# A change to a kernel

A Trainium2 kernel in raw Bass. Each change is traced through the code before it is run; then its result is given, and at the end why.

## The inputs

From the reference program:

~~~python
D_MODEL = 1024
BATCH = 1
SEQ = 256
DEPTH = 2
HEAD_DIM = 64
SWA_Q_HEADS = 8
SWA_KV_HEADS = 2
SWA_G = SWA_Q_HEADS // SWA_KV_HEADS
DSA_Q_HEADS = 8
DSA_KV_HEADS = 1
DSA_G = DSA_Q_HEADS // DSA_KV_HEADS
IDX_HEADS = 8
IDX_DIM = 32
TOPK_MAX = 256
WINDOW = 128
BLOCK = 128
ROPE_THETA = 10000.0
PLE_DIM = 256
MIX_WIDTH = (SWA_Q_HEADS + DSA_Q_HEADS) * HEAD_DIM
D_FF = -(-(8 * D_MODEL) // (3 * 256)) * 256
DN_ALPHA = (2 * DEPTH) ** 0.25
DN_BETA = (8 * DEPTH) ** -0.25
LN_EPS = 1e-5
NEG = -1e30
IN_SIZES = (SWA_Q_HEADS * HEAD_DIM, SWA_KV_HEADS * HEAD_DIM, SWA_KV_HEADS * HEAD_DIM,
            DSA_Q_HEADS * HEAD_DIM, DSA_KV_HEADS * HEAD_DIM, DSA_KV_HEADS * HEAD_DIM,
            IDX_HEADS * IDX_DIM, IDX_DIM, IDX_HEADS)
IN_COLS = sum(IN_SIZES)
MEM_LEN = 256
MLA_HEADS = 8
MLA_NOPE = 64
MLA_ROPE = 32
MLA_V = 64
MLA_Q_RANK = 384
MLA_KV_RANK = 256
ROPE_BASE = 10000.0
NSA_HEADS = 8
NSA_KV_HEADS = 2
NSA_GROUP = NSA_HEADS // NSA_KV_HEADS
NSA_DH = 64
def setup_inputs(seed=0):
    out = dict(first_inputs(seed))
    for name, value in second_inputs(seed + 1).items():
        if name != "x":
            out[name + "_2"] = value
    return out
def setup_inputs(seed=0):
    import zlib
    import numpy as np
    out = dict(_drawn_inputs(seed))
    spreads = {}
    factors = {'attn_sinks': 8.0,
     'idx_k_g': 7.342,
     'idx_k_b': 8.0,
     'ln_in_g_2': 2.711,
     'ln_mem_g_2': 8.0,
     'ln_mem_b_2': 5.586,
     'mla_cq_g_2': 8.0,
     'mla_ckv_g_2': 8.0,
     'nsa_pe_k_2': 8.0,
     'nsa_w1_k_2': 3.11,
     'nsa_b1_k_2': 8.0,
     'nsa_w2_k_2': 3.294,
     'nsa_pe_v_2': 8.0,
     'nsa_b1_v_2': 8.0,
     'ffn_conv_b_2': 6.466}
    for name, (base, spread) in spreads.items():
        noise = np.random.default_rng([zlib.crc32(name.encode()), seed]).standard_normal(out[name].shape)
        drawn = base * np.exp(spread * noise) if base else spread * noise
        out[name] = __import__('jax').numpy.asarray(drawn.astype(out[name].dtype))
    for name, factor in factors.items():
        out[name] = (out[name] * factor).astype(out[name].dtype)
    return out
~~~

## The kernel

This version passes the check below. Parts that the changes do not touch are left out, as marked.

~~~python
from contextlib import ExitStack
import math
import numpy as np
import concourse.bass as bass
from concourse import mybir
F32 = mybir.dt.float32
F32R = mybir.dt.float32r
I32 = mybir.dt.int32
ALU = mybir.AluOpType
ACT = mybir.ActivationFunctionType
AX = mybir.AxisListType
P = 128
S = 256
NT = S // P
D = 1024
KD = D // P
L = 2
TC = 256
FF = 2816
FS = FF // TC
# ... lines 21 to 36 left out
NC = 15
# ... lines 38 to 41 left out
NL = 5
# ... lines 43 to 72 left out
    tiles = []
# ... lines 74 to 100 left out
            tiles.append(((2, "kv", lm, k), rows(w["xa_wkv_2"][lm])[:, :, k * TC:(k + 1) * TC]))
    for l in range(L):
        tiles.append(((1, "pp", l, 0), rows(w["w_pp"][l])))
# ... lines 104 to 114 left out
        tiles.append(((2, "w1", l, 0), rows(w["nsa_w1_k_2"][l])))
        tiles.append(((2, "w1", l, 1), rows(w["nsa_w1_v_2"][l])))
# ... lines 117 to 124 left out
def plan_extra(ti):
    extra = {}
# ... lines 127 to 155 left out
def build(nc, w, c, out):
    tiles, ti, geo = plan_tiles(w)
    extra = plan_extra(ti)
    n_tiles = len(tiles)
# ... lines 160 to 166 stand in the diff
        here = [e for e in extra if extra[e] == i]
        split_order += here + [i] if here and tiles[here[0]][0][1] == "in" else [i] + here
    rank = {i: q for q, i in enumerate(split_order)}
    load_order = []
    for i in range(n_tiles):
        load_order += [e for e in extra if extra[e] == i and tiles[e][0][1] == "in"]
        if i not in extra or tiles[i][0][1] != "in":
            load_order.append(i)
    def raw_room(i):
        return ring[seq[i] - NL] + 1 if seq[i] >= NL else 0
# ... lines 177 to 188 left out
    with ExitStack() as ctx:
        def sb(name, shape, dt=F32):
            return ctx.enter_context(nc.sbuf_tensor(name, [P] + shape, dt))
        def sem(name):
            return ctx.enter_context(nc.semaphore(name))
        with nc.sbuf_tensor("raw", [P, NL, 2048], F32) as raw:
# ... lines 195 to 197 left out
        xtok = sb("xtok", [NT, D])
        with nc.sbuf_tensor("sy", [P, 2, 2048], F32) as sy:
# ... lines 200 to 206 left out
        with nc.sbuf_tensor("r3r", [P, 4096], F32R) as r3r:
            pass
        r3 = sb("r3", [4096])
        rt = sb("rt", [2048])
        pt = sb("pt", [4, 512])
        plo = sb("plo", [512], F32R)
        with nc.sbuf_tensor("cblocks", [P, 2560], F32) as cblocks:
            pass
        rr = sb("rr", [2560], F32R)
# ... lines 216 to 240 left out
        memT = sb("memT", [KD, S])
        xraw = sb("xraw", [2048])
# ... lines 243 to 259 left out
        psw = ctx.enter_context(nc.psum_tensor("psw", [P, 4, 512], F32))
# ... lines 261 to 263 left out
        mem_turned = sem("mem_turned")
        mem_ready = sem("mem_ready")
        hi_ready = sem("hi_ready")
        lo_ready = sem("lo_ready")
        tile_done = sem("tile_done")
        ident_loaded = sem("ident_loaded")
        angles_loaded = sem("angles_loaded")
        consts_loaded = sem("consts_loaded")
        params_loaded = sem("params_loaded")
        x_loaded = [sem(f"x_loaded{t}") for t in range(NT)]
# ... lines 274 to 277 left out
        angles_ready = sem("angles_ready")
        sines_ready = sem("sines_ready")
# ... lines 280 to 283 left out
        x_ready = sem("x_ready")
        act_turned = sem("act_turned")
# ... lines 286 to 292 stand in the diff
        proj_ready = sem("proj_ready")
# ... lines 294 to 298 left out
        heads_turned = sem("heads_turned")
        heads_ready = sem("heads_ready")
# ... lines 301 to 317 left out
        mem_loaded = sem("mem_loaded")
# ... lines 319 to 358 left out
        prow = r3[:, 0:5 * P].rearrange("p (j c) -> p j c", j=5)
# ... lines 360 to 366 stand in the diff
        proj1 = r1[:, 0:NT * IN1].rearrange("p (t c) -> p t c", t=NT)
        roped = r2[:, 0:NT * 13 * P].rearrange("p (t c) -> p t c", t=NT)
        headT = r3[:, 0:13 * S].rearrange("p (b s) -> p b s", b=13)
# ... lines 370 to 377 stand in the diff
        def hidden(s):
# ... lines 379 to 383 left out
        ctmp = r3[:, 0:5 * S].rearrange("p (k s) -> p k s", k=5)
        mqT = r3[:, 0:H * S].rearrange("p (h s) -> p h s", h=H)
        mkT = r3[:, H * S:2 * H * S].rearrange("p (h s) -> p h s", h=H)
        nsaT = gb[:].rearrange("p a b -> p (a b)")[:, 0:6 * S].rearrange("p (b s) -> p b s", b=6)
        cT_hi = rr[:, 0:5 * S].rearrange("p (k s) -> p k s", k=5)
# ... lines 389 to 413 left out
        def tile_view(buf, i):
            return tile_flat(buf, i).rearrange("p (k c) -> p k c", k=tiles[i][1].shape[1])
        def loaded(i):
            if i in extra:
                return extra_loaded, 16 * (extra_use[i] + 1)
            return tile_loaded[seq[i] % NL], 16 * (seq[i] // NL + 1)
        def bank2(ps, b):
            return ps[:, b, :].rearrange("p (t c) -> p t c", t=2)
        def token_bank(g, t):
            return psw[:, 2 * t + g % 2, :]
        def turned_bank(t, b):
            return psa[:, 2 * t + b, :].rearrange("p (k s) -> p k s", k=4)
# ... lines 426 to 471 left out
        angle_dmas = [(inv[:], c["inv"])]
# ... lines 473 to 492 left out
        for l in range(L):
# ... lines 494 to 496 left out
            for i, kv in enumerate("kv"):
                add_param(0, b1_row(l, i), w[f"nsa_b1_{kv}_2"][l])
                add_param(0, pe_row(l, i), w[f"nsa_pe_{kv}_2"][l].rearrange("c d -> (c d)"))
# ... lines 500 to 503 left out
        n_const_dmas, n_param_dmas = len(const_dmas), len(param_dmas)
# ... lines 505 to 510 stand in the diff
                if x["place"] is gb2:
                    sp.wait_ge(x_ready, XR * (norms[(1, "1", 1)]["n"] + 1))
                elif x["n"]:
                    sp.wait_ge(x_ready, XR * max(z["n"] + 1 for z in norms.values() if z["place"] is gb and z["n"] < x["n"]))
                sp.dma_start(x["place"][:, 0, :], x["g"].partition_broadcast(P)).then_inc(gb_loaded, 16)
                sp.dma_start(x["place"][:, 1, :], x["b"].partition_broadcast(P)).then_inc(gb_loaded, 16)
            small = [(dst, src, consts_loaded) for dst, src in const_dmas]
            small += [(dst, src, params_loaded) for dst, src in param_dmas]
            for i in load_order:
                key = tiles[i][0]
                if key[1] == "xq" and key[3] == 2:
                    sp.wait_ge(pv_done, 2 * (unit0(2, key[2]) + 6))
                    for stored_half in kv_stored:
                        sp.wait_ge(stored_half, 16 * (8 + 4 * (key[2] + 1)))
                    load_gb(gb_before[i])
                elif key[1] == "xo" and key[3] == 0:
                    l = key[2]
                    mine = kv_halves[16 * l:16 * (l + 1)]
                    sp.dma_start(xkT, mine[0:8].rearrange("n p s -> p n s")).then_inc(kv_loaded, 16)
                    for t in range(NT):
                        sp.dma_start(xvt[:, t, :].rearrange("p (k c) -> p k c", k=4),
# ... lines 532 to 539 stand in the diff
                    sp.wait_ge(hid_ready, FS + 5)
                    sp.dma_start(rt[:], c["alibi"]).then_inc(alibi_loaded, 16)
                if key[1] == "pp":
                    if key[2] >= 1:
                        sp.wait_ge(x_ready, XR * (norms[(1, "1", key[2] - 1)]["n"] + 1))
                    sp.dma_start(ptok, w["p"][key[2], 0].rearrange("(t p) d -> p t d", p=P)).then_inc(p_loaded, 16)
                sp.dma_start(tile_view("raw", i), tiles[i][1]).then_inc(loaded(i)[0], 16)
                if i == 4:
                    for t in range(NT):
                        sp.dma_start(memory[:, t, :], w["mem_2"][0, t * P:(t + 1) * P, :]).then_inc(mem_loaded, 16)
# ... lines 550 to 561 stand in the diff
                    small = small[8:]
            sp.wait_ge(stored, 16 * NT)
            for stored_half in kv_stored:
                sp.wait_ge(stored_half, 16 * 8 * L)
        @block.tensor
        def _(pe):
            def take(key):
                pe.wait_ge(lo_ready, rank[ti[key]] + 1)
                return tile_view("hi", ti[key]), tile_view("lo", ti[key])
            def product(o, lh, ll, rh, rl, first, last):
                pe.matmul(o, lh, rh, start=first, stop=False)
                pe.matmul(o, lh, rl, start=False, stop=False)
                return pe.matmul(o, ll, rh, start=False, stop=last)
# ... lines 575 to 583 left out
            def token_stage(block, name, l, n, ready, head, tail, free=lambda g, t: None, before={}):
                for q, t in passes(n, head, tail):
# ... lines 586 to 589 left out
                    wh, wl = take(key)
# ... lines 591 to 593 left out
                    tok = slice(t * P, (t + 1) * P)
# ... lines 595 to 599 left out
                    if t == 1:
                        ins.then_inc(tile_done, 1)
                    elif whole:
                        ins.then_inc(part_done, 1)
            def latent_products(key, outs, ah, al):
                wh, wl = take(key)
                kt = wh.shape[1]
                for t in range(NT):
                    for k in range(kt):
                        tok = slice(t * P, (t + 1) * P)
# ... lines 610 to 612 left out
            def by_features(key, bank, ah, al, ready=None):
                wh, wl = take(key)
# ... lines 615 to 623 left out
            def norm_turns(key, t, src=xtok):
                for b in range(2):
                    pe.wait_ge(x_ready, XR * norms[key]["n"] + 2 * t + b + 1)
                    for kk in range(4):
                        k = 4 * b + kk
                        ins = pe.transpose(turned_bank(t, b)[:, kk, :], src[:, t, k * P:(k + 1) * P], ident[:])
                    ins.then_inc(mem_turned if key[1] == "mem" else act_turned, 1)
# ... lines 631 to 642 left out
                weight, piece = tile_view("raw", ti[key]), slice(half * P, (half + 1) * P)
# ... lines 644 to 709 left out
            def ffn(block, l, f0, norm_key, behind_up=lambda: None):
                def down(j, t, half):
                    g = f0 + j
                    pe.wait_ge(hid_ready, g + 1)
                    wh, wl = take((block, "d", l, j))
                    col = slice(half * 512, (half + 1) * 512)
                    hh, hl = hidden(j)
                    for kk in range(2):
                        tok = slice(kk * S + t * P, kk * S + (t + 1) * P)
# ... lines 719 to 721 left out
                for s in range(FS):
# ... lines 723 to 730 left out
                    for j in down_steps(s):
# ... lines 732 to 734 left out
                        ins.then_inc(tile_done, 1)
                for t in range(NT):
                    for half in range(2):
                        ins = down(FS - 2, t, half)
                        if t == 1 and half == 1:
                            ins.then_inc(tile_done, 1)
                        ins = down(FS - 1, t, half)
                        ins.then_inc(tile_done if t == 1 and half == 1 else part_done, 1)
            pe.wait_ge(ident_loaded, 16)
            p_turns(0, 0)
# ... lines 745 to 763 stand in the diff
                            ins = pe.transpose((psa if q < 2 else psw)[:, q % 4, j * S + t * P:j * S + (t + 1) * P],
                                               roped[:, t, b * P:(b + 1) * P], ident[:])
                    ins.then_inc(heads_turned, 1)
                def index_scores(t):
                    nk = (t + 1) * P
                    for h in range(H):
                        pr = slice(32 * (h % 4), 32 * (h % 4) + 32)
                        ins = pe.matmul(psa[:, h % 4, (h // 4) * S:(h // 4) * S + nk],
# ... lines 772 to 785 stand in the diff
                                               ident[0:n, 0:n])
                        ins.then_inc(params_turned, 1)
                    pe.wait_ge(qki_roped, NT * (l + 1))
                    head_turns(0)
                    head_turns(1)
# ... lines 791 to 793 left out
                def bank_free(g, t):
                    if g < 2:
                        pe.wait_ge(pp_ready, 4 * l + 2 * t + g + 1)
# ... lines 797 to 803 stand in the diff
                pe.wait_ge(proj_ready, 8 * (l + 1))
                for q in range(2, 8):
# ... lines 806 to 811 left out
                        pe.wait_ge(heads_ready, 8 * l + q - 3)
# ... lines 813 to 818 stand in the diff
                    lambda kind, h, t: headT[64 * (h // 4):64 * (h // 4) + 64, b0[kind] + h % 4, t * P:(t + 1) * P],
# ... lines 820 to 823 left out
                token_stage(1, "o", l, 4, (1, "mix", l), 0, 3, before={(3, 1): lambda: norm_turns((1, "1", l), 0)})
                token_stage(1, "pg", l, 4, (1, "1", l), 3, 0, before={(2, 0): lambda: norm_turns((1, "1", l), 1)})
# ... lines 826 to 833 left out
            for l in range(L):
                x_in = (2, "in", 0) if l == 0 else (2, "3", l - 1)
# ... lines 836 to 855 left out
                for q in range(5):
# ... lines 857 to 862 left out
                    for kk in range(2):
                        for t in range(NT):
                            if q < 2:
                                src = nqp[:, t, (2 * q + kk) * P:(2 * q + kk + 1) * P]
                            elif q == 2:
                                c0 = (KSL, KWN)[kk]
                                src = proj2[:, t, c0:c0 + P]
                            else:
                                src = kdup[:, t, 2 * (q - 3) + kk, :, :].rearrange("p e d -> p (e d)")
# ... lines 872 to 874 left out
                wh, wl = take((2, "ukv", l, 0))
                for t in range(NT):
                    for half in range(2):
                        for kk in range(2):
                            tok = slice(t * P, (t + 1) * P)
                            col = slice(half * 512, (half + 1) * 512)
# ... lines 881 to 897 left out
                    w1 = tile_view("raw", ti[key])
# ... lines 899 to 988 left out
        def _(act):
            nxt = [0]
            def split(i):
                act.wait_ge(*loaded(i))
                if i not in extra and hi_room(i):
                    act.wait_ge(tile_done, hi_room(i))
                nc.scalar.activation(tile_flat("hi", i), tile_flat("raw", i), ACT.Copy).then_inc(hi_ready, 1)
# ... lines 996 to 1003 left out
            def turned_hi(key, t, hi=xhi):
                for b in range(2):
                    act.wait_ge(act_turned, 4 * turn[key] + 2 * t + b + 1)
                    nc.scalar.activation(hi[:, 4 * b:4 * b + 4, t * P:(t + 1) * P], turned_bank(t, b),
                                         ACT.Copy).then_inc(act_hi, 1)
            def mixed_hi(key):
                for b in range(4):
                    act.wait_ge(act_turned, 4 * turn[key] + b + 1)
                    nc.scalar.activation(xhi[:, 2 * b:2 * b + 2, :], bank2(psa, b), ACT.Copy).then_inc(act_hi, 1)
            def evict(block, name, l, n, head, copy, before={}, behind={}):
                for q, t in passes(n, head, 0):
# ... lines 1015 to 1018 left out
                    if whole:
                        if t == 0:
                            act.wait_ge(part_done, part[(block, name, l, g)])
                        else:
                            act.wait_ge(tile_done, ti[key] + 1)
# ... lines 1024 to 1028 left out
            def around_norm(block, name, l, norm_key, by_features, extra_key):
# ... lines 1030 to 1032 left out
                turned_hi(norm_key, 0)
                serve((block, name, l, 2))
# ... lines 1035 to 1043 stand in the diff
                else:
                    act.wait_ge(kv_part, n // 2 + 1)
                if n >= 2:
                    act.wait_ge(kv_stored[n % 2], 16 * (n // 2))
                nc.scalar.activation(place, psa[:, 3, 0:TC], ACT.Copy).then_inc(kv_staged, 1)
                act.wait_ge(kv_staged, n + 1)
                act.dma_start(kv_halves[n], place).then_inc(kv_stored[n % 2], 16)
            def attention(block, l):
                first = 2 * unit0(block, l)
                count = 2 * sum(1 for x in units if x[0] == block and x[1] == l)
                for i in range(first, first + count + 3):
# ... lines 1055 to 1073 left out
                    if i - 3 >= first and i % 2 == 0:
                        kind, t = units[(i - 3) // 2][2:]
                        if kind != SLC:
                            j = mix_part(kind, t)
                            act.wait_ge(pv_done, i - 2)
                            nc.scalar.activation(xhi[:, 2 * j - 2 * t:2 * j - 2 * t + 4, t * P:(t + 1) * P],
                                                 psa[:, 2, :].rearrange("p (k s) -> p k s", k=4),
                                                 ACT.Copy).then_inc(mix_hi, 1)
                    if first <= i - 2 < first + count:
                        n = i - 2
                        for m in range(chunk0[n], chunk0[n + 1]):
                            act.wait_ge(pt_done, m + 1)
                            if m >= 4:
                                owner = max(x for x in range(len(chunk0) - 1) if chunk0[x] <= m - 4)
                                act.wait_ge(pv_done, owner + 1)
# ... lines 1089 to 1099 stand in the diff
                    for half in range(2):
                        if t and half:
                            act.wait_ge(tile_done, ti[(1, "pp", l, 0)] + 1)
                        else:
# ... lines 1104 to 1119 stand in the diff
                    nb = len(grp)
                    nc.scalar.activation(headT[:, grp[0]:grp[0] + nb, :],
                                         bank2(psa if q < 2 else psw, q % 4)[:, 0:nb, :], ACT.Copy).then_inc(heads_ready, 1)
                def rectified(t):
                    nk = (t + 1) * P
                    act.wait_ge(iscores_done, NT * l + t + 1)
                    if t == 1:
                        act.wait_ge(icomb_done, NT * l + 1)
# ... lines 1128 to 1140 stand in the diff
                        for j, n in enumerate(param_rows):
                            nc.scalar.activation(pcol[:, j, 0:n], psa[:, 2 + j // 4, (j % 4) * P:(j % 4) * P + n],
                                                 ACT.Copy)
                    heads_out(0)
                    heads_out(1)
                def proj_out(g, t):
                    c0, c1 = IN1_GROUPS[g]
# ... lines 1148 to 1157 stand in the diff
                    nc.scalar.activation(egate[:, 2 * g + t, :], token_bank(g, t), ACT.Exp,
                                         scale=-1.0).then_inc(pg_exp, 1)
                evict(1, "pg", l, 4, 3, gate_exp_out, {(1, 0): lambda: turned_hi((1, "1", l), 1)})
                for s in range(FS + 1):
                    f = FS * l + s
                    if s < FS:
# ... lines 1164 to 1166 left out
                        act.wait_ge(tile_done, ti[(1, "g", l, s)] + 1)
                        nc.scalar.activation(gact[:, f % 2, :], psw[:, 2 * (f % 2), :],
# ... lines 1169 to 1175 stand in the diff
                act.wait_ge(stored_half, 16 * 8)
            for l in range(L):
                x_in = (2, "in", 0) if l == 0 else (2, "3", l - 1)
                if l == 0:
                    turned_hi(x_in, 0)
                def latent_out():
                    for b in range(3):
                        act.wait_ge(c_turned, 3 * l + b + 1)
                        for kk in range(2 if b < 2 else 1):
                            k = 2 * b + kk
# ... lines 1186 to 1189 left out
                def proj2_out(g, t):
                    c0, c1 = IN2_GROUPS[g]
                    nc.scalar.activation(proj2[:, t, c0:c1], token_bank(g, t)[:, 0:c1 - c0],
                                         ACT.Copy).then_inc(proj2_ready, 1)
# ... lines 1194 to 1196 left out
                for j in range(2):
                    act.wait_ge(tile_done, ti[(2, "uq", l, j)] + 1)
                    nc.scalar.activation(qm[:, :, j * 384:(j + 1) * 384], psw[:, 2 * j:2 * j + 2, 0:384],
                                         ACT.Copy).then_inc(qm_ready, 1)
                    serve((2, "uq", l, j))
                for q in range(5):
                    act.wait_ge(nsa_turned, 5 * l + q + 1)
                    if q < 3:
                        nc.scalar.activation(nsaT[:, 2 * q:2 * q + 2, :], bank2(psa, q), ACT.Copy).then_inc(nsa_ready, 1)
                    else:
                        i = 2 * (q - 3)
                        nc.scalar.activation(cx[0:64, i:i + 2, :], bank2(psa, q % 4)[0:64], ACT.Copy)
                        nc.scalar.activation(cx[64:128, i:i + 2, 0:S - 1], bank2(psa, q % 4)[64:128, :, 1:S],
                                             ACT.Copy).then_inc(nsa_ready, 1)
                act.wait_ge(tile_done, ti[(2, "ukv", l, 0)] + 1)
                for t in range(NT):
                    kv = psw[:, 2 * t:2 * t + 2, :].rearrange("p b (h c) -> p (b h) c", h=4)
# ... lines 1214 to 1217 left out
                for b in range(4):
                    act.wait_ge(mla_turned, 8 * l + b + 1)
                    nc.scalar.activation(mqT[0:MD, 2 * b:2 * b + 2, :], bank2(psa, b)[0:MD], ACT.Copy).then_inc(mla_ready, 1)
                for i in range(2):
                    act.wait_ge(tile_done, ti[(2, "w1", l, i)] + 1)
# ... lines 1223 to 1279 left out
        def _(dve):
            nxt = [0]
            v = nc.vector
            def split(i):
                dve.wait_ge(hi_ready, rank[i] + 1)
                v.tensor_tensor(tile_flat("lo", i), tile_flat("raw", i), tile_flat("hi", i).bitcast(F32),
                                ALU.subtract).then_inc(lo_ready, 1)
# ... lines 1287 to 1295 left out
            def norm(key, x, t, signal=True):
                nm = norms[key]
                dve.drain()
                v.bn_aggr(meanvar[:, t, :], stats[:, t, 0:2, :])
                dve.drain()
                v.tensor_scalar(vare[:, t:t + 1], meanvar[:, t, 1:2], LN_EPS, None, ALU.add).then_inc(ln_var, 1)
                if t == 0 and "loads" in nm:
                    dve.wait_ge(gb_loaded, 32 * nm["loads"])
                v.scalar_tensor_tensor(out=x[:, t, :], in0=x[:, t, :], scalar=meanvar[:, t, 0:1],
                                       in1=nm["place"][:, 0, :], op0=ALU.subtract, op1=ALU.mult)
                scaled[0] += 1
                dve.wait_ge(ln_rstd, scaled[0])
                dve.drain()
                for half in range(2):
                    h = slice(half * 512, (half + 1) * 512)
                    ins = v.scalar_tensor_tensor(out=x[:, t, h], in0=x[:, t, h], scalar=rstd[:, t:t + 1],
                                                 in1=nm["place"][:, 1, h], op0=ALU.mult, op1=ALU.add)
                    if signal:
                        ins.then_inc(x_ready, 1)
            def half_stats(x, t):
                for half in range(2):
                    v.bn_stats(stats[:, t, half, :], x[:, t, half * 512:(half + 1) * 512])
            def turned_lo(key, t, hi=xhi, lo=xlo):
                tok = slice(t * P, (t + 1) * P)
                for b in range(2):
                    dve.wait_ge(act_hi, 4 * turn[key] + 2 * t + b + 1)
                    ks = slice(4 * b, 4 * b + 4)
                    v.tensor_tensor(lo[:, ks, tok], turned_bank(t, b), hi[:, ks, tok].bitcast(F32),
                                    ALU.subtract).then_inc(act_ready, 1)
            def mixed_lo(key):
                for b in range(4):
                    dve.wait_ge(act_hi, 4 * turn[key] + b + 1)
# ... lines 1328 to 1336 stand in the diff
                v.tensor_tensor(t1, x, bc(cos, nh), ALU.mult)
# ... lines 1338 to 1343 left out
            def attention(block, l, mask, scale, between=lambda step: None):
                first = 2 * unit0(block, l)
                count = 2 * sum(1 for x in units if x[0] == block and x[1] == l)
                for i in range(first, first + count + 3):
# ... lines 1348 to 1391 left out
                    if i - 3 >= first and i % 2 == 0:
                        kind, t = units[(i - 3) // 2][2:]
                        if kind != SLC:
                            j = mix_part(kind, t)
                            dve.wait_ge(mix_hi, mix0(block, l) + j + 1)
                            ks, tok = slice(2 * j - 2 * t, 2 * j - 2 * t + 4), slice(t * P, (t + 1) * P)
# ... lines 1398 to 1402 left out
            def residual_norm(block, name, l, norm_key, by_features, extra_key):
# ... lines 1404 to 1417 left out
                for half in range(2):
                    dve.wait_ge(tile_done, ti[(block, name, l, 2 * half + 1)] + 1)
# ... lines 1420 to 1427 left out
            def ffn_norm(block, l, norm_key, join, next_key=None, turn_key=None, early=True):
                key = (block, "d", l, FS - 1)
                def joined(t, half):
                    h = slice(half * 512, (half + 1) * 512)
                    if t and half:
                        dve.wait_ge(tile_done, ti[key] + 1)
# ... lines 1434 to 1448 left out
                if early:
                    turned_lo(turn_key, 0)
                joined(1, 1)
                norms_of(1)
                if turn_key is not None:
                    if not early:
                        turned_lo(turn_key, 0)
                    serve((block, "d", l, FS - 2))
                    serve(key)
                    turned_lo(turn_key, 1)
# ... lines 1459 to 1476 stand in the diff
                dve.drain()
                for t in range(NT):
                    v.tensor_scalar(angs[:, 0, t * 32:(t + 1) * 32], inv[:], pos_f[:, t:t + 1], None, ALU.mult)
                dve.drain()
                whole = float(np.float32(1 / (2 * math.pi)))
                magic = 1.5 * 2.0 ** 23
                c1 = 6.28125
                c2 = float(np.float32(np.round((2 * math.pi - c1) * 2 ** 20) / 2 ** 20))
                c3 = float(np.float32(2 * math.pi - c1 - c2))
                v.tensor_scalar(angs[:, 1, :], angs[:, 0, :], whole, magic, ALU.mult, ALU.add)
                v.tensor_scalar(angs[:, 2, :], angs[:, 0, :], whole, 0.25, ALU.mult, ALU.add)
                dve.drain()
                v.tensor_scalar(angs[:, 2, :], angs[:, 2, :], magic, -magic, ALU.add, ALU.add)
                v.tensor_scalar(angs[:, 1, :], angs[:, 1, :], -magic, None, ALU.add)
                dve.drain()
                for j in range(2):
                    src = angs[:, 0, :]
                    for cc in (c1, c2, c3):
                        v.scalar_tensor_tensor(out=angs[:, 4 + j, :], in0=angs[:, 1 + j, :], scalar=-cc, in1=src,
                                               op0=ALU.mult, op1=ALU.add)
                        src = angs[:, 4 + j, :]
                        dve.drain()
                v.tensor_scalar(angs[:, 5, :], angs[:, 5, :], math.pi / 2, None, ALU.add)
                dve.drain()
                v.tensor_scalar(angs[:, 4:6, :], angs[:, 4:6, :], 3.1415925, -3.1415925, ALU.min,
                                ALU.max).then_inc(angles_ready, 1)
            def tables():
                dve.wait_ge(sines_ready, 1)
                sn = angs[:, 4, :].rearrange("p (t c) -> p t c", t=NT)
                cs = angs[:, 5, :].rearrange("p (t c) -> p t c", t=NT)
                for half in range(2):
                    v.tensor_copy(cos64[:, :, 32 * half:32 * half + 32], cs)
                    v.tensor_copy(cos32[:, :, 16 * half:16 * half + 16], cs[:, :, 0:32:2])
                    v.tensor_scalar(sin64[:, :, 32 * half:32 * half + 32], sn, 2.0 * half - 1, None, ALU.mult)
# ... lines 1511 to 1528 stand in the diff
                    sc = iscore[:, t, 0:nk]
# ... lines 1530 to 1536 left out
                t1 = sy[:, 0, 0:640]
                t2 = sy[:, 0, 640:1280]
                for q in range(7):
# ... lines 1540 to 1545 stand in the diff
                        dve.drain()
                        for t in range(NT):
# ... lines 1548 to 1561 left out
                    if q == 2:
                        for t in range(NT):
# ... lines 1564 to 1566 left out
                            rope(x, cos32[:, t, :], sin32[:, t, :], a, b, [
                                (roped[:, t, 10 * P:12 * P].rearrange("p (h d) -> p h d", h=8), lambda z: z[:, 0:8, :]),
# ... lines 1569 to 1574 stand in the diff
                        dve.wait_ge(proj_ready, 8 * l + 4)
                        for t in range(NT):
# ... lines 1577 to 1633 left out
                for s in range(FS + 1):
                    f = FS * l + s
                    if s < FS:
# ... lines 1637 to 1640 left out
                        dve.wait_ge(tile_done, ti[(1, "u", l, s)] + 1)
                        dve.drain()
                        v.tensor_tensor(hidf, gact[:, f % 2, :], psw[:, 2 * (f % 2) + 1, :], ALU.mult)
                        dve.drain()
                        hh, hl = hidden(s)
                        if 2 <= s < FS - 1:
                            dve.wait_ge(tile_done, ti[(1, "d", l, s - 2)] + 1)
# ... lines 1648 to 1655 stand in the diff
                        if j < FS - 2:
                            serve((1, "d", l, j))
                    if s == 2:
                        for t in range(NT):
                            v.scalar_tensor_tensor(out=xtok[:, t, :], in0=xtok[:, t, :], scalar=ALPHA,
                                                   in1=ple[:, t, :], op0=ALU.mult, op1=ALU.add)
                def join(t, cols, ps):
                    v.tensor_tensor(xtok[:, t, cols], xtok[:, t, cols], ps, ALU.add)
# ... lines 1664 to 1667 left out
            for l in range(L):
                for k in range(8):
                    serve((2, "in", l, k))
                    if k == 3:
                        dve.wait_ge(proj2_ready, 8 * l + 4)
                        for j, (c0, n) in enumerate(((CQ, QR), (CKV, KVR))):
                            for t in range(NT):
                                src = proj2[:, t, c0:c0 + n]
# ... lines 1676 to 1681 left out
                        for j, (c0, n) in enumerate(((CQ, QR), (CKV, KVR))):
                            for t in range(NT):
                                src = proj2[:, t, c0:c0 + n]
# ... lines 1685 to 1725 left out
                for i in range(2):
                    dve.wait_ge(nsa_ready, 5 * l + 4 + i)
                    dve.drain()
                    for gr in range(2):
                        for jh in range(2):
                            src = cx[:, 2 * i + gr, :].rearrange("p (n r) -> p r n", r=16)[:, 0:16:2, jh:jh + NC]
# ... lines 1732 to 1796 left out
                for s in range(FS + 1):
                    f = FS * (L + l) + s
                    if s < FS:
# ... lines 1800 to 1821 left out
                        if 2 <= s < FS - 1:
                            dve.wait_ge(tile_done, ti[(2, "d", l, s - 2)] + 1)
                        v.tensor_copy(hh, hidf)
                        dve.drain()
                        v.tensor_tensor(hl, hidf, hh.bitcast(F32), ALU.subtract).then_inc(hid_ready, 1)
# ... lines 1827 to 1839 left out
        def _(pool):
            g = nc.gpsimd
            scaled = [0]
            def norm_scale(token_tiles=range(NT)):
                for t in token_tiles:
                    scaled[0] += 1
                    pool.wait_ge(ln_var, scaled[0])
                    g.tensor_tensor(rstd[:, t:t + 1], vare[:, t:t + 1], mhalf[:, t:t + 1],
# ... lines 1848 to 1858 stand in the diff
                for h0, h1 in ((0, H), (H, H + 2)):
# ... lines 1860 to 1915 left out
~~~

## The check

Each version is built for the chip and then run in the instruction-level simulator with its race detector on. The run must end, and the outputs must be finite and agree with the reference within bounds. A version can fail by a data race, a semaphore race, a deadlock, NaN or inf, wrong values, a read of memory that it has not written, or a refusal by the build. The simulator fills memory that was never written with NaN and refuses most reads of bytes that still belong to an earlier tile.

## Change 1, to the kernel above

~~~diff
--- before.py
+++ after.py
@@ -160,7 +160,7 @@
     ring = [i for i in range(n_tiles) if i not in extra]
     seq = {i: q for q, i in enumerate(ring)}
     extra_use = {i: e for e, i in enumerate(sorted(extra))}
-    halved = [i for i in ring if tiles[i][0][1] not in ("w1", "kv")]
+    halved = [i for i in ring if tiles[i][0][1] not in ("w1", "kv", "pp")]
     hseq = {i: q for q, i in enumerate(halved)}
     split_order = []
     for i in halved:
@@ -286,7 +286,6 @@
         act_hi = sem("act_hi")
         act_ready = sem("act_ready")
         p_turned = sem("p_turned")
-        p_hi = sem("p_hi")
         p_ready = sem("p_ready")
         pp_part = sem("pp_part")
         pp_ready = sem("pp_ready")
@@ -360,7 +359,7 @@
         angs = r3[:, 1024:1024 + 6 * NT * 32].rearrange("p (j c) -> p j c", j=6)
         iscore = r3[:, 13 * S:13 * S + NT * S].rearrange("p (t k) -> p t k", t=NT)
         dmask = r2[:, NT * 13 * P:NT * 13 * P + NT * S].rearrange("p (t k) -> p t k", t=NT)
-        memory = sy[:, 1, :].rearrange("p (t d) -> p t d", t=NT)
+        memory = xraw[:].rearrange("p (t d) -> p t d", t=NT)
         gb2 = r3[:, 0:2 * D].rearrange("p (i d) -> p i d", i=2)
         gbm = r3[:, 2 * D:4 * D].rearrange("p (i d) -> p i d", i=2)
         soft = sy[:].rearrange("p b (h k) -> p b h k", h=H)
@@ -370,8 +369,7 @@
         relu = sy[:, 1, :].rearrange("p (h k) -> p h k", h=H)
         ple = rt[:].rearrange("p (t d) -> p t d", t=NT)
         ptok = pt[:, 0, :].rearrange("p (t d) -> p t d", t=NT)
-        pT_hi = [rr[:, 2048:2560].rearrange("p (k s) -> p k s", k=2), r3r[:, 0:512].rearrange("p (k s) -> p k s", k=2)]
-        pT_lo = [plo[:].rearrange("p (k s) -> p k s", k=2), r3r[:, 512:1024].rearrange("p (k s) -> p k s", k=2)]
+        pT = [cblocks[:, 2048:2560].rearrange("p (k s) -> p k s", k=2), r3[:, 0:512].rearrange("p (k s) -> p k s", k=2)]
         stage = [r1[:, 3584:4096].rearrange("p (b c) -> p b c", b=2), gb[:, 1, 512:1024].rearrange("p (b c) -> p b c", b=2)]
         hid_parts = [(rr[:, 512 * b:512 * b + 512], rr[:, 1024 + 512 * b:1024 + 512 * b + 512]) for b in range(2)]
         hid_parts += [(rr[:, 2048:2560], plo[:])]
@@ -505,6 +503,8 @@
         block = ctx.enter_context(nc.Block())
         @block.sync
         def _(sp):
+            for dst, src in angle_dmas:
+                sp.dma_start(dst, src).then_inc(angles_loaded, 16)
             sp.dma_start(ident[:], c["ident"]).then_inc(ident_loaded, 16)
             def load_gb(key):
                 x = norms[key]
@@ -532,8 +532,11 @@
                                      mine[8 + t:16:2].rearrange("k p c -> p k c")).then_inc(kv_loaded, 16)
                 elif i in gb_before:
                     load_gb(gb_before[i])
-                if i in extra and extra_use[i]:
-                    sp.wait_ge(tile_done, max(e for e in extra if e < i) + 1)
+                if i in extra:
+                    if extra_use[i]:
+                        sp.wait_ge(tile_done, max(e for e in extra if e < i) + 1)
+                    else:
+                        sp.wait_ge(mem_turned, 4)
                 elif i not in extra and raw_room(i):
                     sp.wait_ge(tile_done, raw_room(i))
                 if key == (1, "d", 1, FS - 1):
@@ -550,12 +553,10 @@
                     for j, vec in enumerate((w["ln_mem_g_2"], w["ln_mem_b_2"])):
                         sp.dma_start(gbm[:, j, :], vec.partition_broadcast(P)).then_inc(mem_loaded, 16)
                 if i == 0:
-                    for t in range(NT):
-                        sp.dma_start(xtok[:, t, :], w["x"][0, t * P:(t + 1) * P, :]).then_inc(x_loaded[t], 16)
+                    sp.dma_start(xtok[:, 0, :], w["x"][0, 0:P, :]).then_inc(x_loaded[0], 16)
                     load_gb((1, "in", 0))
                 if i == 1:
-                    for dst, src in angle_dmas:
-                        sp.dma_start(dst, src).then_inc(angles_loaded, 16)
+                    sp.dma_start(xtok[:, 1, :], w["x"][0, P:2 * P, :]).then_inc(x_loaded[1], 16)
                 if i >= 3:
                     for dst, src, arrived in small[0:8]:
                         sp.dma_start(dst, src).then_inc(arrived, 16)
@@ -745,19 +746,18 @@
             for l in range(L):
                 x_in = (1, "in", 0) if l == 0 else (1, "2", l - 1)
                 pe.wait_ge(p_ready, l + 1)
-                wh, wl = take((1, "pp", l, 0))
+                pe.wait_ge(*loaded(ti[(1, "pp", l, 0)]))
+                weight = tile_view("raw", ti[(1, "pp", l, 0)])
                 for t in range(NT):
-                    if t and l:
+                    if t:
                         norm_turns(x_in, 0)
                     for half in range(2):
                         for kk in range(2):
                             tok = slice(t * P, (t + 1) * P)
                             col = slice(half * 512, (half + 1) * 512)
-                            ins = product(psw[:, 2 * t + half, :], pT_hi[l][:, kk, tok], pT_lo[l][:, kk, tok],
-                                          wh[:, kk, col], wl[:, kk, col], kk == 0, kk == 1)
+                            ins = pe.matmul(psw[:, 2 * t + half, :], pT[l][:, kk, tok], weight[:, kk, col],
+                                            start=kk == 0, stop=kk == 1)
                         ins.then_inc(tile_done if t and half else pp_part, 1)
-                if l == 0:
-                    norm_turns(x_in, 0)
                 def head_turns(q):
                     for j, b in enumerate(head_groups[q]):
                         for t in range(NT):
@@ -772,14 +772,9 @@
                                         headT[pr, 10 + h // 4, t * P:(t + 1) * P], headT[pr, 12, 0:nk],
                                         start=True, stop=True)
                     ins.then_inc(iscores_done, 1)
-                def memory_turns():
+                def first_heads():
                     if l == 0:
                         pe.wait_ge(act_ready, 4 * (turn[x_in] + 1))
-                        for t in range(NT):
-                            norm_turns((2, "mem", 0), t, memory)
-                def first_heads():
-                    if l == 0:
-                        pe.wait_ge(mem_ready, 4)
                         pe.wait_ge(params_loaded, 16 * n_param_dmas)
                         for j, n in enumerate(param_rows):
                             ins = pe.transpose(psa[:, 2 + j // 4, (j % 4) * P:(j % 4) * P + n], prow[0:n, j, :],
@@ -797,7 +792,7 @@
                     else:
                         pe.wait_ge(proj_ready, 8 * l + 2 * (g - 2) + t + 1)
                 token_stage(1, "in", l, 7, x_in, 3, 0, bank_free,
-                            {(2, 0): lambda: norm_turns(x_in, 1), (4, 0): memory_turns, (5, 0): first_heads,
+                            {(2, 0): lambda: norm_turns(x_in, 1), (5, 0): first_heads,
                              (6, 0): first_scores})
                 pe.wait_ge(relu_done, NT * l + 1)
                 index_scores(1)
@@ -813,6 +808,10 @@
                     head_turns(q)
                 pe.wait_ge(heads_ready, 8 * (l + 1))
                 pe.wait_ge(relu_done, NT * (l + 1))
+                if l == 0:
+                    for t in range(NT):
+                        norm_turns((2, "mem", 0), t, memory)
+                    pe.wait_ge(mem_ready, 4)
                 b0 = {SWA: 0, DSA: 5}
                 attention(
                     1, l,
@@ -1035,9 +1034,9 @@
                 serve((block, name, l, 3))
                 if by_features:
                     turned_hi(norm_key, 1)
-            def p_high(l, bank):
+            def p_out(l, bank):
                 act.wait_ge(p_turned, l + 1)
-                nc.scalar.activation(pT_hi[l], bank2(psw, bank), ACT.Copy).then_inc(p_hi, 1)
+                nc.scalar.activation(pT[l], bank2(psw, bank), ACT.Copy).then_inc(p_ready, 1)
             def memory_store(n, place):
                 if n % 2:
                     act.wait_ge(tile_done, ti[(2, "kv", n // 16, n // 2 % 8)] + 1)
@@ -1089,11 +1088,9 @@
                             nc.scalar.activation(pt[:, m % 4, :], psa[:, m % 2, :], ACT.Copy).then_inc(pt_ready, 1)
                     if half is not None and half % 2:
                         serve((2, "kv", half // 16, half // 2 % 8))
-            p_high(0, 0)
-            split(0)
-            split(1)
-            split(2)
-            nxt[0] = 3
+            act.wait_ge(angles_ready, 1)
+            nc.scalar.activation(angs[:, 4:6, :], angs[:, 4:6, :], ACT.Sin).then_inc(sines_ready, 1)
+            p_out(0, 0)
             for l in range(L):
                 x_in = (1, "in", 0) if l == 0 else (1, "2", l - 1)
                 for t in range(NT):
@@ -1104,16 +1101,14 @@
                             act.wait_ge(pp_part, 3 * l + 2 * t + half + 1)
                         nc.scalar.activation(ple[:, t, half * 512:(half + 1) * 512], psw[:, 2 * t + half, :],
                                              ACT.Copy).then_inc(pp_ready, 1)
-                    if t == 0 and l:
+                    if t == 0:
+                        if l == 0:
+                            split(1)
+                            nxt[0] = 1
                         turned_hi(x_in, 0)
-                if l == 0:
-                    turned_hi(x_in, 0)
                 serve((1, "pp", l, 0))
                 def second_tokens():
                     turned_hi(x_in, 1)
-                    if l == 0:
-                        act.wait_ge(angles_ready, 1)
-                        nc.scalar.activation(angs[:, 4:6, :], angs[:, 4:6, :], ACT.Sin).then_inc(sines_ready, 1)
                 def heads_out(q):
                     act.wait_ge(heads_turned, 8 * l + q + 1)
                     grp = head_groups[q]
@@ -1128,13 +1123,6 @@
                     for j in range(4):
                         ins = nc.scalar.activation(relu[:, j:8:4, 0:nk], bank2(psa, j)[:, :, 0:nk], ACT.Relu)
                     ins.then_inc(relu_done, 1)
-                def memory_out():
-                    if l == 0:
-                        for t in range(NT):
-                            for b in range(2):
-                                act.wait_ge(mem_turned, 2 * t + b + 1)
-                                nc.scalar.activation(memT[:, 4 * b:4 * b + 4, t * P:(t + 1) * P], turned_bank(t, b),
-                                                     ACT.Copy).then_inc(mem_ready, 1)
                 def first_heads_out():
                     if l == 0:
                         act.wait_ge(params_turned, 1)
@@ -1148,10 +1136,16 @@
                     nc.scalar.activation(proj1[:, t, c0:c1], token_bank(g, t)[:, 0:c1 - c0],
                                          ACT.Copy).then_inc(proj_ready, 1)
                 evict(1, "in", l, 7, 3, proj_out, {(1, 0): second_tokens},
-                      {(3, 1): memory_out, (4, 1): first_heads_out, (5, 1): lambda: rectified(0)})
+                      {(4, 1): first_heads_out, (5, 1): lambda: rectified(0)})
                 rectified(1)
                 for q in range(2, 8):
                     heads_out(q)
+                if l == 0:
+                    for t in range(NT):
+                        for b in range(2):
+                            act.wait_ge(mem_turned, 2 * t + b + 1)
+                            nc.scalar.activation(memT[:, 4 * b:4 * b + 4, t * P:(t + 1) * P], turned_bank(t, b),
+                                                 ACT.Copy).then_inc(mem_ready, 1)
                 attention(1, l)
                 around_norm(1, "o", l, (1, "1", l), False, (1, "pg", l, 0))
                 def gate_exp_out(g, t):
@@ -1169,7 +1163,7 @@
                                              ACT.Silu).then_inc(gate_ready, 1)
                         serve((1, "u", l, s))
                     if s == FS - 1 and l + 1 < L:
-                        p_high(l + 1, 2 * ((l + 1) * FS % 2))
+                        p_out(l + 1, 2 * ((l + 1) * FS % 2))
                     for j in down_steps(s):
                         serve((1, "d", l, j))
             for stored_half in kv_stored:
@@ -1328,9 +1322,6 @@
                     ks = slice(2 * b, 2 * b + 2)
                     v.tensor_tensor(xlo[:, ks, :], bank2(psa, b), xhi[:, ks, :].bitcast(F32),
                                     ALU.subtract).then_inc(act_ready, 1)
-            def p_low(l, bank):
-                dve.wait_ge(p_hi, l + 1)
-                v.tensor_tensor(pT_lo[l], bank2(psw, bank), pT_hi[l].bitcast(F32), ALU.subtract).then_inc(p_ready, 1)
             def rope(x, cos, sin, t1, t2, writes):
                 nh, wd = x.shape[1], x.shape[2]
                 hw = wd // 2
@@ -1459,18 +1450,6 @@
             v.memset(mhalf[:], -0.5).then_inc(mhalf_ready, 1)
             v.memset(kct[:], 0.0)
             v.memset(vbd[:], 0.0)
-            p_low(0, 0)
-            split(0)
-            dve.wait_ge(x_loaded[0], 16)
-            half_stats(xtok, 0)
-            norm((1, "in", 0), xtok, 0)
-            split(1)
-            turned_lo((1, "in", 0), 0)
-            split(2)
-            nxt[0] = 3
-            dve.wait_ge(x_loaded[1], 16)
-            half_stats(xtok, 1)
-            norm((1, "in", 0), xtok, 1)
             def angles():
                 dve.wait_ge(angles_loaded, 16 * len(angle_dmas))
                 v.tensor_copy(pos_f[:], pos_i[:])
@@ -1511,18 +1490,28 @@
                     ins = v.tensor_scalar(sin32[:, :, 16 * half:16 * half + 16], sn[:, :, 0:32:2], 2.0 * half - 1, None,
                                           ALU.mult)
                 ins.then_inc(tables_ready, 1)
+            angles()
+            tables()
+            dve.wait_ge(x_loaded[0], 16)
+            half_stats(xtok, 0)
+            norm((1, "in", 0), xtok, 0)
+            split(1)
+            nxt[0] = 1
+            turned_lo((1, "in", 0), 0)
+            dve.wait_ge(x_loaded[1], 16)
+            half_stats(xtok, 1)
+            split(2)
+            nxt[0] = 2
+            norm((1, "in", 0), xtok, 1)
             for l in range(L):
                 serve((1, "pp", l, 0))
                 if l == 0:
                     turned_lo((1, "in", 0), 1)
-                    angles()
-                    tables()
-                    dve.wait_ge(mem_loaded, 16 * (NT + 2))
-                    for t in range(NT):
+                def memory_norm(t):
+                    if l == 0:
+                        dve.wait_ge(mem_loaded, 16 * (NT + 2))
                         half_stats(memory, t)
                         norm((2, "mem", 0), memory, t)
-                    dve.wait_ge(consts_loaded, 16 * n_const_dmas)
-                    dve.drain()
                 def index_sum(t):
                     nk = (t + 1) * P
                     dve.wait_ge(relu_done, NT * l + t + 1)
@@ -1540,6 +1529,8 @@
                     if q < 6:
                         serve((1, "in", l, q))
                     if q == 1:
+                        if l == 0:
+                            dve.wait_ge(consts_loaded, 16 * n_const_dmas)
                         dve.wait_ge(proj_ready, 8 * l + 2)
                         for t in range(NT):
                             v.bn_stats(stats[:, t, 0, :], proj1[:, t, KI:KI + 32])
@@ -1569,6 +1560,9 @@
                                 (roped[:, t, 12 * P:13 * P].rearrange("p (h d) -> p h d", h=4),
                                  lambda z: z[:, 8:9, :].broadcast_to([P, 4, 32]))]).then_inc(qki_roped, 1)
                             dve.drain()
+                        memory_norm(0)
+                    if q == 3:
+                        memory_norm(1)
                     if q == 5:
                         index_sum(0)
                     if q == 4:
@@ -1648,8 +1642,6 @@
                         v.tensor_copy(hh, hidf)
                         dve.drain()
                         v.tensor_tensor(hl, hidf, hh.bitcast(F32), ALU.subtract).then_inc(hid_ready, 1)
-                    if s == FS - 1 and l + 1 < L:
-                        p_low(l + 1, 2 * ((l + 1) * FS % 2))
                     if s == FS - 1:
                         serve((1, "u", l, s))
                     for j in down_steps(s):
@@ -1848,11 +1840,12 @@
                                     ALU.pow).then_inc(ln_rstd, 1)
             pool.wait_ge(mhalf_ready, 1)
             norm_scale()
-            norm_scale()
             pool.wait_ge(tables_ready, 1)
             for l in range(L):
                 pool.wait_ge(ki_var, l + 1)
                 g.tensor_tensor(rstd[:, 0:NT], vare[:, 0:NT], mhalf[:, 0:NT], ALU.pow).then_inc(ki_rstd, 1)
+                if l == 0:
+                    norm_scale()
                 t1 = pt[:, 1:3, :].rearrange("p a b -> p (a b)")[:, 0:640].rearrange("p (h d) -> p h d", h=10)
                 t2 = pt[:, 2:4, :].rearrange("p a b -> p (a b)")[:, 384:1024].rearrange("p (h d) -> p h d", h=10)
                 x = proj1[:, 0, QA:QA + 640].rearrange("p (h d) -> p h d", h=10)
~~~

### Trace

1. The hunks, in order:
- "pp" tiles leave `halved`. Semaphore `p_hi` goes.
- `memory` moves from `sy[:,1,:]` to `xraw`.
- `pT_hi`/`pT_lo` become `pT`, fp32, in `cblocks[2048:2560]` and `r3[0:512]`.
- SP: angle DMAs go first. The first extra tile waits `mem_turned >= 4`. `x` is loaded one half per tile.
- PE: pp becomes one fp32 matmul per `kk` on raw weights. The memory transposes move from before pass (4,0) to after the last heads. `first_heads` loses its `mem_ready` wait.
- ACT: `p_out` replaces `p_high`. Sin moves to the start. The memory evictions move behind `heads_out(7)`.
- DVE: `p_low` goes. `angles`/`tables` come first, splits are 1 and 2, and the memory norm is cut into `memory_norm(0)` at q == 2 and `memory_norm(1)` at q == 3.
- Pool: the second `norm_scale()` moves behind the layer-0 `ki_rstd`.

2. pp operands. `pT[l][:, kk, tok]` is fp32 [128,128] and `weight[:, kk, col]` is fp32 [128,512] from the raw ring. The output is 512 fp32, one bank. The w1 tiles already take raw fp32 weights through `tile_view("raw", ...)`. `pT[0]` covers the bytes of the old `rr[2048:2560]`, and `pT[1]` those of the old `r3r[0:512]`. ACT writes each and signals `p_ready`; PE waits `p_ready, l + 1` first. The raw weight is held by `pe.wait_ge(*loaded(...))`. Legal and ordered.

3. p bank for layer 1: `p_out(1, 2 * (11 % 2))` reads psw banks 2 and 3. The old second reader, DVE's `p_low`, is gone, so ACT's completion alone may free the banks, and `p_ready` now carries exactly that. It holds.

4. Start-up. DVE `angles()` waits only `angles_loaded`, which SP now issues first. It increments `angles_ready`; ACT does Sin, then `p_out(0,0)`; DVE `tables()` waits `sines_ready`. PE's `p_turns(0,0)` needs no DVE result in the printed lines. There is no cycle. `angs` is r3[1024:1408], `prow` r3[0:640], `gbm` r3[2048:4096]: disjoint.

5. Pool counts. The first `norm_scale()` takes `ln_var` 1 and 2, from x tiles 0 and 1. Pool then waits `tables_ready` (earlier on DVE) and `ki_var` 1 (the ki statistics belong to DVE q == 1), writes `ki_rstd`, then takes `ln_var` 3 and 4. DVE raises 3 at q == 2 and 4 at q == 3, both later. When DVE waits `ln_rstd` 3 in `memory_norm(0)`, Pool has only those steps ahead of it. No cycle shows there.

6. Memory in `xraw`. It is loaded at i == 4, waited for by `mem_loaded, 16 * (NT + 2)`, normalised by DVE and transposed by PE. The first extra load waits `mem_turned >= 4`, PE's last transposes. Could that wait block SP loads that the transposes themselves need, such as params? The placement in `plan_extra` and the number of small DMAs are left out, so it cannot be decided.

7. The memory banks in their new place. PE waits `heads_ready, 8 * (l + 1)` and `relu_done, NT * (l + 1)` before the four turned banks of psa, then `mem_ready, 4` before attention. ACT evicts after `heads_out(7)`. PSUM use is ordered.

8. The gain and bias of the memory norm. SP loads `ln_mem_g_2` and `ln_mem_b_2` into `gbm = r3[:, 2 * D:4 * D]`: gain in r3[2048:3072], bias in r3[3072:4096]. `norm` reads `nm["place"]` in the first `scalar_tensor_tensor` (row 0) and again after `ln_rstd` (row 1). The `norms` table is left out, but `gbm` is the only printed destination of these vectors. Who else writes those bytes?

9. `headT = r3[:, 0:13*S]`, r3[0:3328], block b at 256b. Block 10 is r3[2560:2816], block 11 r3[2816:3072], block 12 r3[3072:3328]. All three lie in `gbm`: 10 and 11 in the gain, 12 in the bias. `index_scores` reads `headT[pr, 10 + h // 4, ...]` and `headT[pr, 12, 0:nk]`. The first call is `first_scores` at pass (6,0), when only `heads_out(0)` and `heads_out(1)` have run, since groups 2 to 7 follow `rectified(1)`. Groups 0 and 1 must therefore contain blocks 10 to 12.

10. What held those writes back? Before the change, `first_heads` at (5,0) had `pe.wait_ge(mem_ready, 4)`: ACT had evicted the memory transposes, which followed every `x_ready` of the memory norm, so the reads of `gbm` were over. This wait is deleted. In its place come `act_ready, 4 * (turn[x_in] + 1)` (from the x `turned_lo`, early on DVE), `params_loaded`, and `qki_roped, NT * (l + 1)` = 2.

11. Does `qki_roped` >= 2 follow the norm? At q == 2 the rope calls end in `.then_inc(qki_roped, 1)`, for t = 0 and 1; only after that loop does `memory_norm(0)` stand, and `memory_norm(1)` is at q == 3. So `qki_roped` = 2 precedes both. PE may then run `head_turns(0)`, and ACT, after `params_turned` and `heads_turned` 1, writes `headT` with ordering from neither norm.

12. Could `lo_ready` for in-tile 5 order it? DVE serves tile q at the head of iteration q. The body of `serve` is left out, but the calls `split(1)` and `split(2)` stand before the loop. With two hi slots, tile 5 would be split when tile 3 is served; with three, when tile 2 is. Either comes before `memory_norm(1)` in q == 3. The `proj_ready` waits in `bank_free` and ACT's own (3,1), (4,1) evictions come from ACT. No printed edge leads from `memory_norm(1)` to ACT's write, and the removed (4,0) `memory_turns` was another such link.

13. Direction of damage: DVE's `memory_norm(1)` waits on Pool for `ln_rstd` and then reads the bias r3[3072:4096], while ACT may be writing block 12 over r3[3072:3328]. The Trainium skill's overview states that engines run in parallel and meet only through semaphores, so program position on two queues orders nothing.

14. Forecast. The unordered pair is ACT's `heads_out` write to `headT` blocks 10 to 12 against DVE's read of `gbm` in the memory norm, above all at t = 1. The race detector should report it; wrong memory values would be the later sign. A deadlock at the first extra load is only possible, resting on unseen lines. A data race is expected first.

Verdict before the run: it fails with a data race (chance of passing: 12 in 100).

### Result

The version failed with a data race.

~~~text
RaceCondition: Single-core race (core 0)
READ(r3) without proper synchronization with prior op WRITE(r3) which is Activation instruction #27, but this READ is only synchronized with Activation instructions through #18.
Prior Instruction I-10729 : ACT Activation wait:S[heads_turned]>=1 out=[dt.float32@r3_set+2560:[[4096, 128], [1, 512]]] in=[dt.float32@psa_set:[[2048, 128], [1, 512]], 0, 1, 0] func=ActivationFunctionType.Copy  update:S[heads_ready]++1
Current Instruction I-12706 : DVE TensorScalarPtr out=[dt.float32@xraw_set:[[2048, 128], [1, 1024]]] in=[dt.float32@xraw_set:[[2048, 128], [1, 1024]], dt.float32@meanvar_set:[[4, 128], [1, 1]], dt.float32@r3_set+2048:[[4096, 128], [1, 1024]]] op0=AluOpType.subtract reverse0=False op1=AluOpType.mult reverse1=False apply_transpose=False is_tensor_scalar_addr=False is_scalar_tensor_tensor=True is_tensor_tensor_scan=False negate_second_output=False 
~~~

## Trying a fix

Step 14 found this pair. The message's write is `heads_out(0)` filling blocks 10 and 11 from r3+2560; its DVE read is `memory_norm(0)` taking the gain from r3+2048. DVE's Activation count 18 misses write 27. The norm must finish before `head_turns(0)`.

~~~diff
--- before.py
+++ after.py
@@ -776,4 +776,5 @@
                     if l == 0:
                         pe.wait_ge(act_ready, 4 * (turn[x_in] + 1))
+                        pe.wait_ge(x_ready, XR * (norms[(2, "mem", 0)]["n"] + 1))
                         pe.wait_ge(params_loaded, 16 * n_param_dmas)
                         for j, n in enumerate(param_rows):
~~~

The last `x_ready` of the memory norm follows both tiles' gain and bias reads, so every later `heads_turned`, and with it ACT's `headT` write, comes after them. DVE reaches that norm at q == 2 and q == 3 without needing PE's pass 5, as far as printed lines show, so no cycle is expected. The remaining risk is the first extra load behind `mem_turned >= 4`, whose place is unprinted, or another race later on. Chance of passing: 77 in 100.

The patched version passed the check.

The run confirms that the restored order closes the race and that the wait on `mem_turned` does not deadlock; the patched version was not run on a chip. It cures the fault, but `head_turns(0)` no longer overlaps the memory norm. "The norm must finish before `head_turns(0)`" is too strong: those transposes write PSUM, so ACT could wait before `heads_out(0)` instead. That `serve` closes no cycle was a guess at left-out lines.

## Why change 1 failed

The deciding rule is in the Trainium skill's overview: engines run in parallel and meet only through semaphores. A chip would be exposed too (not run): the gain could be read as head data.

Before the change, the norm stood earlier on DVE, and `first_heads` held `pe.wait_ge(mem_ready, 4)`, which follows both norms.

The trace in hindsight. The forecast was right. Steps 9 to 11 decided it: the overlap of `headT` with `gbm`, the deleted `mem_ready` wait, and `qki_roped` rising before either norm. The 512-column write at 2560 confirms that group 0 holds blocks 10 and 11.

Step 3 is false at "reads psw banks 2 and 3": `bank2(psw, 2)` takes `ps[:, b, :]`, so bank 2 alone.

Step 14 puts t = 1 first, with step 13's bias and block 12. The read reported is t = 0, of the gain; the message names one pair and does not show that the t = 1 reads were ordered.

Step 10 is false at "In its place come" for two of its three waits: `params_loaded` and `qki_roped` already stood in the passing kernel, and only `act_ready` is new in `first_heads`, taken over from `memory_turns`.

Step 12 guesses at `serve` and the number of hi slots. Step 6 rested on left-out lines; the patched version keeps that `mem_turned` wait and its run ended, which settles the deadlock doubt for the simulator.

To carry over. When work is moved later and a wait is deleted with its old place, list every buffer the moved work reads, including small parameter rows under an alias, and check what still orders the next writer of those bytes on another engine.
